# A change to a kernel

A Trainium2 kernel in raw Bass. Each change is traced through the code before it is run; then its result is given, and at the end why.

## The inputs

From the reference program:

~~~python
D_MODEL = 1024
BATCH = 1
SEQ = 1024
DEPTH = 2
GRID_W = 64
CTX_LEN = 256
EPS = 1e-6
F_GROUPS = 4
F_GDIM = 64
F_WIDTH = F_GROUPS * F_GDIM
NA_HEADS = 8
HEAD_DIM = 64
NA_WIDTH = NA_HEADS * HEAD_DIM
NA_WIN_R = 8
NA_WIN_C = 16
ATTN_SCALE = HEAD_DIM ** -0.5
ROPE_BASE = 10000.0
ROPE_HALF = HEAD_DIM // 2
ROPE_PER_AXIS = HEAD_DIM // 4
CONV_WIDTH = 256
CONV_K = 3
N_BRANCH = 3
COL_F = 0
COL_Q = COL_F + F_WIDTH
COL_K = COL_Q + NA_WIDTH
COL_V = COL_K + NA_WIDTH
COL_CX = COL_V + NA_WIDTH
COL_CB = COL_CX + CONV_WIDTH
COL_CC = COL_CB + CONV_WIDTH
COL_G = COL_CC + CONV_WIDTH
IN_WIDTH = COL_G + N_BRANCH * D_MODEL
N_EXPERTS = 16
N_GROUPS = 4
EXPERTS_PER_GROUP = N_EXPERTS // N_GROUPS
TOPK_GROUPS = 1
TOP_K = 2
D_EXPERT = 512
MOE_BLOCK = 128
kernel_name = 'hybrid_fourier_na_conv_grouped_moe_dit'
_drawn_inputs = setup_inputs
def setup_inputs(seed: int = 0) -> dict:
    key = jax.random.key(seed)
    ks = jax.random.split(key, 24)
    D = D_MODEL
    def nrm(k, shape, scale):
        return jax.random.normal(k, shape, jnp.float32) * scale
    return {
        'x': nrm(ks[0], (BATCH, SEQ, D), 1.0),
        'c': nrm(ks[1], (BATCH, D), 1.0),
        'ctx': nrm(ks[2], (BATCH, CTX_LEN, D), 1.0),
        'c_ctx': nrm(ks[3], (D,), 1.0),
        'ada_w': nrm(ks[4], (DEPTH, D, 6 * D), 0.5 * D ** -0.5),
        'ada_b': nrm(ks[5], (DEPTH, 6 * D), 0.02),
        'norm1_g': 1.0 + nrm(ks[6], (DEPTH, D), 0.05),
        'w_in': nrm(ks[7], (DEPTH, D, IN_WIDTH), D ** -0.5),
        'qn_g': 1.0 + nrm(ks[8], (DEPTH, HEAD_DIM), 0.05),
        'kn_g': 1.0 + nrm(ks[9], (DEPTH, HEAD_DIM), 0.05),
        'rpb': nrm(ks[10], (DEPTH, NA_HEADS, 2 * NA_WIN_R - 1, 2 * NA_WIN_C - 1), 0.2),
        'conv_w': nrm(ks[11], (DEPTH, CONV_K, CONV_WIDTH), CONV_K ** -0.5),
        'w_f': nrm(ks[12], (DEPTH, F_WIDTH, D), F_WIDTH ** -0.5),
        'w_na': nrm(ks[13], (DEPTH, NA_WIDTH, D), NA_WIDTH ** -0.5),
        'w_cv': nrm(ks[14], (DEPTH, CONV_WIDTH, D), CONV_WIDTH ** -0.5),
        'w_o': nrm(ks[15], (DEPTH, D, D), D ** -0.5),
        'norm2_g': 1.0 + nrm(ks[16], (DEPTH, D), 0.05),
        'router_w': nrm(ks[17], (D, N_EXPERTS), D ** -0.5),
        'router_b': nrm(ks[18], (N_EXPERTS,), 0.01),
        'w1': nrm(ks[19], (DEPTH, N_EXPERTS, D, D_EXPERT), D ** -0.5),
        'w3': nrm(ks[20], (DEPTH, N_EXPERTS, D, D_EXPERT), D ** -0.5),
        'w2': nrm(ks[21], (DEPTH, N_EXPERTS, D_EXPERT, D), D_EXPERT ** -0.5),
    }
def setup_inputs(seed=0):
    import zlib
    import numpy as np
    out = dict(_drawn_inputs(seed))
    spreads = {}
    factors = {'qn_g': 5.909, 'kn_g': 5.512, 'rpb': 6.499}
    for name, (base, spread) in spreads.items():
        noise = np.random.default_rng([zlib.crc32(name.encode()), seed]).standard_normal(out[name].shape)
        drawn = base * np.exp(spread * noise) if base else spread * noise
        out[name] = __import__('jax').numpy.asarray(drawn.astype(out[name].dtype))
    for name, factor in factors.items():
        out[name] = (out[name] * factor).astype(out[name].dtype)
    return out
~~~

## The kernel

This version passes the check below. Parts that the changes do not touch are left out, as marked.

~~~python
import concourse.bass as bass
from concourse import mybir
from contextlib import ExitStack
import numpy as np
F32 = mybir.dt.float32
F32R = mybir.dt.float32r
I32 = mybir.dt.int32
ALU = mybir.AluOpType
ACT = mybir.ActivationFunctionType
AX = mybir.AxisListType
P = 128
D = 1024
# ... lines 13 to 20 left out
NT = (SEQ + CTX) // P
# ... lines 22 to 57 left out
A_X = 0
A_H = A_X + NT * D
A_ATT = A_H + NT * D
# ... lines 61 to 68 left out
    def __init__(self, sem, base=0):
        self.sem, self.base, self.n = sem, base, 0
# ... lines 71 to 76 left out
def hybrid_backbone(nc, a, out):
    with ExitStack() as es:
        def sb(name, shape, dt=F32):
            return es.enter_context(nc.sbuf_tensor(name, shape, dt))
        wide = [es.enter_context(nc.psum_tensor(f"wide{i}", [P, 1024], F32)) for i in range(2)]
        banks = [w[:, 512 * i:512 * i + 512] for w in wide for i in range(2)]
# ... lines 83 to 89 left out
        ident = sb("ident", [P, P])
# ... lines 91 to 93 left out
        state = dict(
            nc=nc, a=a, out=out, banks=banks, wide=wide, vec=vec, mod=mod, scale1=scale1, ident=ident, eps=eps_col,
# ... lines 96 to 111 left out
        def sem(name):
            n = names["used"]
            names["used"] += 1
            assert n < STAGE_SEMS
            return stage_semaphores.enter_context(
                nc.semaphore(f"{name}_{names['stage']}", num=sets[names["stage"] % 2][n]))
# ... lines 118 to 130 left out
        def place(at, *dims, dtype=F32):
            skip = at % 8
            start, n = at - skip, int(np.prod(dims)) + skip
            assert start + n <= ARENA
            if (start, n, dtype) not in placed:
                kind = "part" if dtype == F32R else "place"
                placed[start, n, dtype] = nc.alloc_sbuf_tensor_at(f"{kind}_{start}_{n}", [P, n], dtype,
                                                                  offset=arena_base + 4 * start)
            return shaped(placed[start, n, dtype][:, skip:n], dims)
# ... lines 140 to 142 left out
        state["sem"], state["place"], state["clear_last"] = sem, place, clear_last
# ... lines 144 to 159 left out
PLAN_BEFORE = 97
# ... lines 161 to 168 left out
RT_TOTAL = RT_ROW + 1
# ... lines 170 to 173 left out
def keep_turning(s, pe, bank, count):
    for _ in range(count):
        pe.matmul(bank[:, 0:P], s["ident"][:], s["ident"][:], start=True, stop=True)
# ... lines 177 to 180 left out
def apart(eng, passed):
    eng.sem_inc(passed, 1)
class Modulations:
    CH = 12
    def __init__(self, s, first, count, weights, rows, order=None):
        self.s, self.weights, self.rows = s, weights, rows
        self.chunks = order or range(first, first + count)
        sem = s["sem"]
        self.loaded = [sem(f"ada_w_loaded_{i}") for i in range(len(weights))]
        self.product, self.copied = sem("mod_product"), sem("mod_rows_copied")
        self.turned, self.kept = sem("mod_turned"), sem("mod_kept")
# ... lines 192 to 215 left out
            dve.tensor_copy(self.rows[32 * j:32 * j + 2], self.s["banks"][6][32 * j:32 * j + 2, :])\
# ... lines 217 to 225 left out
    def keep(self, dve, i):
        layer, chunk = divmod(self.chunks[i], self.CH)
        dve.wait_ge(self.turned, i + 1)
        at = V_ADAB + layer * 48 + 4 * chunk
        dve.tensor_tensor(self.s["mod"][:, layer, 4 * chunk:4 * chunk + 4, :],
                          self.s["banks"][7][:, 0:8].rearrange("p (t w) -> p t w", w=2),
                          self.s["vec"][:, at:at + 4].unsqueeze(2).broadcast_to([P, 4, 2]), ALU.add)\
            .then_inc(self.kept, 1)
FIRST_CHUNKS = 4
CONV_CHUNKS = 2
GATE_CHUNKS = 2 * Modulations.CH - FIRST_CHUNKS - CONV_CHUNKS
# ... lines 237 to 244 left out
def arrive_and_project(s, layer, last):
    nc, sem, place, part, vec, mod, banks = (s[k] for k in ("nc", "sem", "place", "part", "vec", "mod", "banks"))
    HI, LO, U = part(A_H, NT, KD, P), part(A_X, NT, KD, P), place(A_U, NT, F_WIDTH)
    X, XN = place(A_H, NT, D), place(A_X, NT, D)
# ... lines 249 to 251 left out
    at = A_ATT
# ... lines 253 to 265 left out
    at = A_ATT + 26624
# ... lines 267 to 320 left out
    with nc.Block() as block:
        @block.sync
        def _(sp):
            s["clear_last"](sp)
            if layer == 0:
                def load_x(t):
                    rows = s["a"]["x"][0][t * P:(t + 1) * P] if t < NTX else \
                        s["a"]["ctx"][0][(t - NTX) * P:(t - NTX + 1) * P]
                    sp.dma_start(X[:, t], rows).then_inc(s_x[t], 16)
# ... lines 330 to 346 left out
            else:
# ... lines 348 to 350 left out
                for t in range(NT):
# ... lines 352 to 354 left out
                    if t == 3:
                        for q in range(NTX, NT):
                            sp.dma_start(X[:, q], s["x_rows"][q * P:(q + 1) * P]).then_inc(s_x[q], 16)
# ... lines 358 to 379 left out
        def _(pe):
# ... lines 381 to 383 left out
            def turn(t):
# ... lines 385 to 389 left out
                for h in range(2):
                    for j in range(4):
                        mm = pe.transpose(banks[4 + 2 * (t % 2) + h][:, j * P:(j + 1) * P],
                                          XN[:, t, (4 * h + j) * P:(4 * h + j + 1) * P], s["ident"][:])
# ... lines 394 to 479 left out
        def _(act):
# ... lines 481 to 489 left out
            def measure(t):
                if layer:
                    act.wait_ge(s_up, t + 1)
                    act.dma_start(s["x_rows"][t * P:(t + 1) * P], X[:, t]).then_inc(s_xst[t % 4], 16)
# ... lines 494 to 499 left out
                act.activation(to, X[:, t], ACT.Square, accum_out=sq[:, t:t + 1]).then_inc(s_x2, 1)
# ... lines 501 to 520 left out
            if layer == 0:
# ... lines 522 to 526 left out
                act.dma_start(s["ident"][:], s["a"]["consts"][:, C_ID:C_ID + P]).then_inc(s_small, 16)
# ... lines 528 to 591 left out
        def _(dve):
# ... lines 593 to 596 left out
            def update(t):
# ... lines 598 to 603 left out
                dve.tensor_tensor(X[:, t], X[:, t], XN[:, t], ALU.add).then_inc(s_up, 1)
            def scale(t):
# ... lines 606 to 610 left out
                dve.scalar_tensor_tensor(XN[:, t], X[:, t], rstd[:, t:t + 1], gain[w], ALU.mult, ALU.mult)\
                    .then_inc(s_a, 1)
            def norm(t):
# ... lines 614 to 617 left out
                dve.tensor_tensor(XN[:, t], XN[:, t], shift[w], ALU.add).then_inc(s_xn, 1)
# ... lines 619 to 627 left out
            if layer == 0:
# ... lines 629 to 651 left out
                dve.tensor_tensor(XN[:, 0], XN[:, 0], shift[0], ALU.add).then_inc(s_xn, 1)
# ... lines 653 to 684 left out
            for m, (c, t) in enumerate(second):
# ... lines 686 to 696 left out
                dve.tensor_reduce(ssum[:, b], sqb[b].rearrange("p (h d) -> p h d", d=HD), AX.X,
                                  ALU.add).then_inc(s_ss, 1)
# ... lines 699 to 716 left out
        def _(pool):
# ... lines 718 to 720 left out
            for m, (c, t) in enumerate(second):
# ... lines 722 to 733 left out
                if t < NTX:
                    rots += 2
                    pool.wait_ge(s_rot, rots)
                    pool.tensor_tensor(res[r], res[r], rot[b], ALU.add).then_inc(s_res, 1)
                else:
                    pool.sem_inc(s_res, 1)
# ... lines 740 to 750 left out
def conv_branch(s, layer, last):
    nc, sem, place, vec, banks = s["nc"], s["sem"], s["place"], s["vec"], s["banks"]
# ... lines 753 to 760 left out
    at = A_ATT + 4096 + 512
# ... lines 762 to 768 left out
    if layer == 0:
        ada = Modulations(s, FIRST_CHUNKS, CONV_CHUNKS, [place(A_ATT, KD, 512)],
# ... lines 771 to 784 left out
    with nc.Block() as block:
        @block.sync
        def _(sp):
            s["clear_last"](sp)
            if layer == 0:
                for i in range(CONV_CHUNKS):
                    ada.load(sp, i)
# ... lines 792 to 795 left out
            if layer == 0:
                sp.wait_ge(ada.product, CONV_CHUNKS)
# ... lines 798 to 801 left out
        def _(pe):
            turn = None
            for n, (j, (t0, tn, _)) in enumerate(work):
# ... lines 805 to 809 left out
                for q in range(3):
# ... lines 811 to 818 left out
                    if turn is not None:
                        ada.turn(pe, turn)
                        turn = None
                    if 3 * n + q in ada_at:
                        turn = ada_at[3 * n + q]
                        ada.multiply(pe, turn)
            if layer == 0:
                pe.wait_ge(ada.kept, CONV_CHUNKS)
# ... lines 827 to 845 left out
        def _(dve):
# ... lines 847 to 851 left out
            if layer == 0:
                ada.clear_rows(dve)
            keep = None
            done = Count(s_y)
            for n, (j, (t0, tn, off)) in enumerate(work):
                for q in range(3):
                    if q == 2:
                        dve.wait_ge(s_x, n + 1)
                        multiplied(dve, n, 2)
                        if n == NW:
                            dve.wait_ge(s_y, done.now())
                        dve.tensor_tensor(u[:, off + t0:off + t0 + tn], banks[3 * (n % 2) + 2][:, 0:tn],
                                          xc[n % 2][:, 0:tn], ALU.mult).then_inc(s_u, 1)
                    if keep is not None:
                        ada.keep(dve, keep)
                        keep = None
                    if 3 * n + q in ada_at:
                        keep = ada_at[3 * n + q]
                        ada.copy(dve, keep)
# ... lines 871 to 873 left out
                for t0, tn, off in segs:
                    w = [vec[:, V_CONV + layer * 6 + j * 3 + i:V_CONV + layer * 6 + j * 3 + i + 1] for i in range(3)]
                    yy = y[:, t0:t0 + tn]
                    if done.n:
                        dve.wait_ge(s_y, done.now())
                    done.up(dve.tensor_scalar(yy, u[:, off:off + tn], w[0], None, ALU.mult))
                    for i in (1, 2):
                        dve.wait_ge(s_y, done.now())
                        done.up(dve.scalar_tensor_tensor(yy, u[:, off + i:off + i + tn], w[i], yy,
                                                         ALU.mult, ALU.add))
                    dve.wait_ge(s_y, done.now())
                    dve.wait_ge(s_g, n + 1)
                    done.up(dve.tensor_tensor(YC[:, j, t0:t0 + tn], yy, YC[:, j, t0:t0 + tn], ALU.mult))
            if layer == 0:
                dve.wait_ge(ada.kept, CONV_CHUNKS)
            dve.wait_ge(s_y, done.now())
def fourier_branch(s, layer, last):
    nc, sem, place, banks = s["nc"], s["sem"], s["place"], s["banks"]
    U, FT = place(A_U, NT, F_WIDTH), place(A_FT, 2, TOK)
    H = SEQ // 2
    at = A_R
# ... lines 895 to 901 left out
    at = A_R + 16384
# ... lines 903 to 908 left out
    with nc.Block() as block:
# ... lines 910 to 971 left out
        def _(dve):
            for ct in range(2):
                dve.wait_ge(s_fm, ct + 1)
                dve.wait_ge(s_odd, ct + 1)
                dve.tensor_tensor(FT[:, ct, 0:H], banks[4 + 2 * ct][:, 0:H], odd[ct], ALU.add).then_inc(s_f, 1)
# ... lines 977 to 986 left out
    place = s["place"]
# ... lines 988 to 1000 left out
    to = attention_inputs(s)[2][(pair * 6 + k) % 3]
# ... lines 1002 to 1004 left out
def attention(s, layer, last):
    nc, sem, place, banks, wide, ident = s["nc"], s["sem"], s["place"], s["banks"], s["wide"], s["ident"]
    ATT = place(A_ATT, PAIRS, TOK)
    at = A_R
# ... lines 1009 to 1018 left out
    at = A_QK + 2 * TOK + 3 * BIAS_SLOT
# ... lines 1020 to 1062 left out
    with nc.Block() as block:
        @block.sync
        def _(sp):
# ... lines 1066 to 1086 left out
            sp.sem_inc(s_q, 16 * NQD)
            sp.sem_inc(s_k, 16)
            sp.sem_inc(s_bias[0], 32)
# ... lines 1090 to 1112 left out
        def _(pe):
            def turn(pair, half):
# ... lines 1115 to 1121 left out
                for bank, src, of in ((0, qs, q_tiles), (2, ks, k_tiles)):
                    for i, t in enumerate(of):
                        mm = pe.transpose(banks[bank + i // 4][:, i % 4 * P:(i % 4 + 1) * P], src[:, t], ident[:])
                    if of:
                        mm.then_inc(s_kt, 1)
                    else:
                        pe.sem_inc(s_kt, 1)
# ... lines 1129 to 1148 left out
            def turn_probs(n):
                k = KEYS // P if local(n) else CTX // P
                for h in range(2):
# ... lines 1152 to 1154 left out
                    for m in range(min(k, 4)):
                        mm = pe.transpose(banks[4 + h][:, m * P:(m + 1) * P], pr[n % 2][h][:, m * P:(m + 1) * P],
                                          ident[:])
                    mm.then_inc(s_t[h], 1)
            def turn_rest(n):
# ... lines 1160 to 1163 left out
                if k > 4:
                    for h in range(2):
                        pe.transpose(banks[6][:, h * P:(h + 1) * P], pr[n % 2][h][:, 4 * P:5 * P], ident[:])
                ri = st[n % 4][:, 6:8].unsqueeze(2).broadcast_to([P, 2, 64])
                for h in range(2):
                    mm = pe.matmul(banks[6][64 * h:64 * h + 64, 2 * P:3 * P], ri[:, h], ident[:], start=True, stop=True)
# ... lines 1170 to 1185 left out
            done, turns = 0, 0
            for step, (what, i, half) in enumerate(steps):
# ... lines 1188 to 1190 left out
                if done:
                    pe.wait_ge(s_bi, 2 * done)
# ... lines 1193 to 1200 left out
                done += 1
# ... lines 1202 to 1214 left out
        def _(dve):
# ... lines 1216 to 1221 left out
            def add_bias(n):
# ... lines 1223 to 1228 left out
                for h in range(2):
# ... lines 1230 to 1236 left out
                    dve.tensor_tensor_reduce(out=pr[n % 2][h][:, 0:w], in0=wide[h][:, 0:w], in1=to_add, scale=1.0,
                                             scalar=-3e38, op0=ALU.add, op1=ALU.max,
# ... lines 1239 to 1285 left out
        def _(act):
            def copy_queries(pair, half, turns):
# ... lines 1288 to 1290 left out
                elif last:
                    act.sem_inc(s_qc, 1)
# ... lines 1293 to 1327 left out
def load_gate_weights(s, sp, layer, chunk, q, loaded):
    at, n = q * KD + sum(BRANCH_KS[:q]), KD + BRANCH_KS[q]
    sp.dma_start(s["place"](GATE_W_AT[q], n, P), s["a"]["w_gates"][layer, bass.ds(chunk, 1), :, at:at + n]
# ... lines 1331 to 1333 left out
def gates_and_merge(s, layer, last):
    nc, sem, place, banks, part = s["nc"], s["sem"], s["place"], s["banks"], s["part"]
# ... lines 1336 to 1339 left out
    at = A_R + KD * TOK
    wb = [place(GATE_W_AT[q], KD + branches[q][1], P) for q in range(3)]
    wlo = [part(GATE_W_AT[q], KD, P) for q in range(3)]
    whi = [part(at + 4608 + q * 1024, KD, P) for q in range(3)]
    at += 4608 + 3072
    whole = 2 if last else 0
    if last:
        tail = NTX * D
        src_hi = [part(A_R + KD * SEQ, 2, SEQ), (part(A_H + tail, 2, SEQ), part(A_X + tail, 2, SEQ))]
        src_lo = [part(A_FT, 2, TOK), part(A_ATT, PAIRS, TOK)]
        bhi = [part(A_ATT, PAIRS, TOK)[:, 0:1, SEQ:TOK], part(A_ATT, PAIRS, TOK)[:, 1:3, SEQ:TOK]]
        blo = [part(GATE_W_AT[q], KD + branches[q][1], P)[:, KD:] for q in range(2)]
        s_shi, s_slo, s_bhi, s_blo = sem("branches_hi"), sem("branches_lo"), sem("branch_weights_hi"), \
            sem("branch_weights_lo")
    sg = [place(at + i * 512, 512) for i in range(2)]
    prod = [place(at + 1024 + i * 512, 512) for i in range(2)]
    spans = [(0, 512), (512, 512)] + ([] if last else [(1024, 256)])
    NS = len(spans)
    s_w = [sem(f"gate_w_loaded_{q}") for q in range(3)]
    s_whi, s_wlo = sem("weights_hi"), sem("weights_lo")
    s_gm, s_bm, s_sg, s_pr, s_mg = sem("gate_product"), sem("branch_product"), sem("gate_ready"), sem("gated"), sem("merged")
    s_pool, s_wo = sem("gpsimd_passed"), sem("w_o_loaded")
    s_zero, s_fill = sem("zeros"), sem("slots_filled")
    zeros = place(ARENA - D, D)
# ... lines 1364 to 1375 stand in the diff
        return src_hi[0][:, k] if q == 0 else src_hi[1][k // 2][:, k % 2]
    def pairs_of(x):
        return x.rearrange("p (a b) n -> p a (b n)", b=2)
    def first_ada(i, b, q):
        return i * 3 + (3 * b + q + FIRST_CHUNKS + CONV_CHUNKS)
    def ada_steps(i, b, q, n):
        return i * 48 + (48 * b + 16 * q + n + 1)
    def chunks(eng, body, between=None):
        with eng.Fori(0, KD - 3, 2) as i:
            for b in range(2):
                body(i, b, False, ada)
        if between is not None:
            between()
        for b in range(2):
            body(KD - 2, b, b == 1, False)
    with nc.Block() as block:
        @block.sync
        def _(sp):
            s["clear_last"](sp)
            sp.sem_inc(s_w[0], 16)
            sp.sem_inc(s_w[2], 16)
            load_gate_weights(s, sp, layer, 0, 1, s_w[1])
            with sp.Fori(1, KD, 1) as i:
                for q in range(3):
# ... lines 1400 to 1413 left out
        def _(pe):
            pe.sem_inc(s_bm, U)
            def body(i, b, final, modulate):
                for n, (q, span) in enumerate(work):
                    t0, tn = spans[span]
                    src, ks = branches[q]
                    if span == 0:
                        pe.wait_ge(s_w[q], i * 16 + (b * 16 + 16))
                        pe.wait_ge(s_whi, i * 3 + (b * 3 + q + 1))
                        pe.wait_ge(s_wlo, i * 3 + (b * 3 + q + 1))
                    pe.wait_ge(s_pr, i * U + (b * U + n + 1))
                    for k in range(KD):
                        mm = split_product(pe, by_tile(banks[2 * (n % 3)][:, 0:tn]), (whi[q][:, k, :], wlo[q][:, k, :]),
                                           (tiles_of(HI, k, t0, tn), tiles_of(LO, k, t0, tn)), k == 0, k == KD - 1)
                    mm.then_inc(s_gm, 1)
                    if q < whole:
                        if span == 0:
                            pe.wait_ge(s_slo, (2, 6)[q])
                            pe.wait_ge(s_blo, i * 2 + (b * 2 + q + 1))
                        for k in range(ks):
                            mm = split_product(pe, banks[2 * (n % 3) + 1][:, 0:tn],
                                               (bhi[q][:, k // 2, k % 2 * P:k % 2 * P + P], blo[q][:, k]),
                                               (high(q, k)[:, t0:t0 + tn], src_lo[q][:, k, t0:t0 + tn]),
                                               k == 0, k == ks - 1)
                    for k in range(ks if q >= whole else 0):
                        mm = pe.matmul(banks[2 * (n % 3) + 1][:, 0:tn], wb[q][:, KD + k, :], src[:, k, t0:t0 + tn],
                                       start=k == 0, stop=k == ks - 1)
# ... lines 1441 to 1454 stand in the diff
            def round_weights(i, q):
                act.wait_ge(s_w[q], i * 16 + 16)
                act.activation(whi[q], wb[q][:, 0:KD], ACT.Copy).then_inc(s_whi, 1)
                if q < whole:
                    act.activation(bhi[q], pairs_of(wb[q][:, KD:]), ACT.Copy).then_inc(s_bhi, 1)
            def load_piece(i, b, q, p):
                act.wait_ge(s_ac, ada_steps(i, b, q, max(4 * p - 4, 0)))
                act.dma_start(pieces[p % 2], ada_w[bass.ds(first_ada(i, b, q), 1), :, 2 * p:2 * p + 2]
                              .rearrange("o p k n -> p (o k) n")).then_inc(s_pl[p % 2], 16)
            def body(i, b, final, modulate):
                for n, (q, span) in enumerate(work):
                    tn, m = spans[span][1], b * U + n
                    if modulate and n == 0 and b == 0:
                        load_piece(i, b, q, 0)
                        load_piece(i, b, q, 1)
                    if span == 0 and not (final and q == 2):
                        round_weights(i + (b + (q + 1) // 3), (q + 1) % 3)
                    act.wait_ge(s_gm, i * U + (m + 1))
                    act.wait_ge(s_pr, i * U + (m + 2))
                    act.activation(sg[m % 2][:, 0:tn], banks[2 * (n % 3)][:, 0:tn], ACT.Sigmoid).then_inc(s_sg, 1)
                    if modulate and span == 0:
                        load_piece(i, b, q, 2)
                        load_piece(i, b, q, 3)
                    if modulate and span == 1 and (b, q) != (1, 2):
                        for p in range(2):
                            act.wait_ge(s_ac, ada_steps(i, b, q, 12 + 4 * p))
                            load_piece(i, b + (q + 1) // 3, (q + 1) % 3, p)
            round_weights(0, 0)
            for q in range(whole):
                for k in range(branches[q][1]):
                    act.activation(high(q, k), branches[q][0][:, k, 0:SEQ], ACT.Copy).then_inc(s_shi, 1)
            chunks(act, body)
        @block.vector
        def _(dve):
            def leave_weights(i, q):
                dve.wait_ge(s_whi, i * 3 + (q + 1))
                dve.tensor_tensor(wlo[q], wb[q][:, 0:KD], whi[q].bitcast(F32), ALU.subtract).then_inc(s_wlo, 1)
                if q < whole:
                    dve.wait_ge(s_bhi, i * 2 + (q + 1))
                    dve.tensor_tensor(pairs_of(blo[q]), pairs_of(wb[q][:, KD:]), bhi[q].bitcast(F32), ALU.subtract)\
                        .then_inc(s_blo, 1)
            def add_piece(i, b, q, p):
                dve.wait_ge(s_pl[p % 2], i * 96 + (96 * b + 32 * q + 16 * (p // 2) + 16))
                for kk in range(2):
                    for w in range(2):
                        n = 4 * p + 2 * kk + w
                        col = s["silu"][:, 2 * p + kk, w:w + 1]
                        if n >= 2:
                            dve.wait_ge(s_ac, ada_steps(i, b, q, n - 1))
                            dve.scalar_tensor_tensor(sums[:, w], pieces[p % 2][:, kk], col, sums[:, w], ALU.mult, ALU.add)\
                                .then_inc(s_ac, 1)
# ... lines 1506 to 1513 stand in the diff
                for n, (q, span) in enumerate(work):
                    (t0, tn), m = spans[span], b * U + n
                    if span == 0 and not (final and q == 2):
                        leave_weights(i + (b + (q + 1) // 3), (q + 1) % 3)
                    if modulate and span < 2:
                        add_piece(i, b, q, 2 * span)
                        add_piece(i, b, q, 2 * span + 1)
                    dve.wait_ge(s_sg, i * U + (m + 1))
                    dve.wait_ge(s_bm, i * U + (m + U + 1))
                    if q == 0:
                        to = MERGED[:, bass.ds(i + b, 1), t0:t0 + tn].rearrange("p o n -> p (o n)")
                    else:
                        c = b * 2 * NS + n - NS
                        to = prod[c % 2][:, 0:tn]
                        dve.wait_ge(s_mg, i * (2 * NS) + (c + 1))
                    dve.tensor_tensor(to, banks[2 * (n % 3) + 1][:, 0:tn], sg[m % 2][:, 0:tn], ALU.mult)\
                        .then_inc(s_pr, 1)
                    if modulate and span == 2:
                        keep_mods(i, b, q)
# ... lines 1533 to 1539 stand in the diff
                    dve.wait_ge(s_shi, 2 * q + k + 1)
                    dve.tensor_tensor(src_lo[q][:, k, 0:SEQ], branches[q][0][:, k, 0:SEQ], high(q, k).bitcast(F32),
# ... lines 1542 to 1548 stand in the diff
                if ada:
                    pool.wait_ge(s_sum, GATE_CHUNKS)
                pool.memset(zeros, 0.0).then_inc(s_zero, 1)
            def body(i, b, final, modulate):
                for n, (q, span) in enumerate(work):
                    if q == 0:
                        continue
                    t0, tn = spans[span]
                    c = b * 2 * NS + n - NS
                    pool.wait_ge(s_pr, i * U + (b * U + n + 4))
                    pool.wait_ge(s_mg, i * (2 * NS) + (c + 2))
                    to = MERGED[:, bass.ds(i + b, 1), t0:t0 + tn].rearrange("p o n -> p (o n)")
                    apart(pool, s_pool)
                    pool.tensor_tensor(to, to, prod[c % 2][:, 0:tn], ALU.add).then_inc(s_mg, 1)
            pool.sem_inc(s_mg, 2)
            chunks(pool, body, clear)
            pool.wait_ge(s_mg, 2 + KD * NS * 2)
def broadcast_columns(s, pe, columns, bank):
    for j, col in enumerate(columns):
        mm = pe.matmul(bank[:, j * P:(j + 1) * P], col.broadcast_to([P, P]), s["ident"][:], start=True, stop=True)
    return mm
def mix_and_route(s, layer, last):
    nc, sem, place, vec, mod, banks, part = (s[k] for k in ("nc", "sem", "place", "vec", "mod", "banks", "part"))
    NQ = NTX if last else NT
    NW = 1 if last else 2
    MERGED, MLO, MHI = merged_rows(s, last), part(A_R, KD, SEQ if last else TOK), part(A_H, NT, KD, P)
    at = A_R + KD * TOK
    wo = [place(A_ATT, KD, 512), place(at, KD, 512)]
    wlo = [part(A_ATT, KD, 512), part(at, KD, 512)]
    whi = [part(A_ATT + 4096, KD, 512), part(at + 4096, KD, 512)]
    g1 = place(A_ATT + 8192, 2, D)
    X, H2 = [place(i * D, D) for i in range(3)], [place((3 + i) * D, D) for i in range(3)]
    mul, add = place(6 * D, 2, D), place(8 * D, 2, D)
    HT2 = [place(A_H + t * D, KD, P) for t in range(NQ)]
    junk = [place(A_H + t * D, D) for t in range(NQ)]
    at = A_R + KD * TOK + 8192
# ... lines 1585 to 1588 left out
    ones = place(at + KD * EXP + RT_TOTAL, P)
# ... lines 1590 to 1595 left out
        at, size = free[0], int(np.prod(dims))
# ... lines 1597 to 1605 left out
    nb, acc, nbr, cmp, cols, before = cell(8), cell(EXP), cell(EXP), cell(EXP), cell(8), cell(EXP)
# ... lines 1607 to 1612 left out
    s_b, s_bc, s_sh, s_mul, s_one = sem("mod_rows"), sem("mod_rows_copied"), sem("scale2"), sem("scale2_gain"), \
        sem("ones")
# ... lines 1615 to 1633 left out
    with nc.Block() as block:
        @block.sync
        def _(sp):
            s["clear_last"](sp)
            def load_x(t):
# ... lines 1639 to 1642 left out
                sp.dma_start(X[t % 3], rows).then_inc(s_xl[t % 3], 16)
# ... lines 1644 to 1654 left out
            for t in range(NQ):
# ... lines 1656 to 1665 left out
                sp.dma_start(to[t * P:(t + 1) * P], X[t % 3]).then_inc(s_xst[t % 3], 16)
# ... lines 1667 to 1683 left out
        def _(pe):
# ... lines 1685 to 1705 left out
            def turn(t):
# ... lines 1707 to 1711 left out
                for h in range(2):
                    if t == NQ - 1 and h:
                        pe.wait_ge(s_h2, NQ + 1)
                    for j in range(4):
                        mm = pe.transpose(banks[4 + h][:, j * P:(j + 1) * P],
                                          H2[t % 3][:, (4 * h + j) * P:(4 * h + j + 1) * P], s["ident"][:])
# ... lines 1718 to 1729 left out
            def rank(p):
                if p == 0:
                    pe.wait_ge(s_one, 1)
# ... lines 1733 to 1738 left out
                pe.matmul(banks[7][:, EXP:2 * EXP], ones, M[p % 2][:, 0], start=False, stop=False)
                pe.matmul(banks[7][:, 0:2 * EXP].rearrange("p (t e) -> p t e", e=EXP), ones,
# ... lines 1741 to 1769 left out
            pe.matmul(banks[6][0:EXP, 32:33], MS[(NQ // 2 - 1) % 2], ones[:, 0:1], start=True, stop=True).then_inc(s_cnt, 1)
# ... lines 1771 to 1775 left out
            for j in range(2):
                mm = pe.matmul(banks[5][0:1, j * P:(j + 1) * P], cols[:, j:j + 1], s["ident"][:], start=True, stop=True)
# ... lines 1778 to 1780 left out
        def _(act):
# ... lines 1782 to 1798 left out
            def square_half(h):
                t, cs = NQ - 1, slice(h * 512, (h + 1) * 512)
                act.wait_ge(s_x, order(t, h) + 1)
                act.activation(junk[t - 1 + h][:, cs], X[t % 3][:, cs], ACT.Square, accum_out=sqh[:, h:h + 1]).then_inc(s_sq, 1)
# ... lines 1803 to 1816 left out
            def norm(t):
                act.wait_ge(s_x, updated(t))
                act.activation(junk[t], X[t % 3], ACT.Square, accum_out=sq[:, t:t + 1]).then_inc(s_sq, 1)
# ... lines 1820 to 1822 left out
            def copy_rows(n):
                v, w, h = broadcasts[n]
                act.wait_ge(s_b, n + 1)
                act.activation((g1, mul, add)[v][:, w, h * 512:(h + 1) * 512], banks[4 + n % 4][:], ACT.Copy)\
# ... lines 1827 to 1851 left out
        def _(dve):
# ... lines 1853 to 1860 left out
            def update(t, h):
# ... lines 1862 to 1869 left out
                dve.tensor_tensor(X[t % 3][:, cs], X[t % 3][:, cs], tmp[n % 2], ALU.add).then_inc(s_x, 1)
            def norm(t):
# ... lines 1872 to 1879 left out
                for h in range(parts):
                    cs = slice(h * D // parts, (h + 1) * D // parts)
                    dve.scalar_tensor_tensor(H2[t % 3][:, cs], X[t % 3][:, cs], rstd[:, t:t + 1], mul[:, w, cs],
                                             ALU.mult, ALU.mult).then_inc(s_a, 1)
                    dve.wait_ge(s_a, t + h + 1)
                    dve.tensor_tensor(H2[t % 3][:, cs], H2[t % 3][:, cs], add[:, w, cs], ALU.add).then_inc(s_h2, 1)
            def per_tile(x, n):
                return x.unsqueeze(2).broadcast_to([P, 2, n])
            def mark_groups(p):
                Sc = S[p % 2]
                dve.wait_ge(s_sg, p + 1)
                do(dve.tensor_tensor(SB, Sc, vec[:, V_RB:V_RB + EXP].unsqueeze(1).broadcast_to([P, 2, EXP]), ALU.add))
                g = SB.rearrange("p t (g e) -> p (t g) e", e=4)
                do(dve.tensor_tensor(hi, g[:, :, 0:2], g[:, :, 2:4], ALU.max))
                do(dve.tensor_tensor(both, g[:, :, 0:2], g[:, :, 2:4], ALU.add))
                do(dve.tensor_tensor(top, hi[:, :, 0], hi[:, :, 1], ALU.add))
# ... lines 1896 to 1898 left out
                do(dve.tensor_reduce(one, top2, AX.X, ALU.max))
                do(dve.tensor_tensor(mark2, top2, per_tile(one, 4), ALU.is_equal))
                do(dve.tensor_tensor(mark2, mark2, desc[:, 0:4].unsqueeze(1).broadcast_to([P, 2, 4]), ALU.mult))
                do(dve.tensor_reduce(one, mark2, AX.X, ALU.max))
                do(dve.tensor_tensor(mark2, mark2, per_tile(one, 4), ALU.not_equal))
                do(dve.scalar_tensor_tensor(g, mark.unsqueeze(2).broadcast_to([P, 8, 4]), NEG, g, ALU.mult, ALU.add))
            def choose(p):
                to = OH[p % 2]
                for j in range(2):
                    chosen = to[:, j].rearrange("p (t e) -> p t e", e=EXP)
                    do(dve.tensor_reduce(one, SB, AX.X, ALU.max))
                    do(dve.tensor_tensor(T1, SB, per_tile(one, EXP), ALU.is_equal))
                    do(dve.tensor_tensor(T1, T1, desc.unsqueeze(1).broadcast_to([P, 2, EXP]), ALU.mult))
                    do(dve.tensor_reduce(one, T1, AX.X, ALU.max))
                    do(dve.tensor_tensor(chosen, T1, per_tile(one, EXP), ALU.is_equal))
                    if j == 0:
                        do(dve.scalar_tensor_tensor(SB, chosen, 2 * NEG, SB, ALU.mult, ALU.add))
                if p >= 2:
                    dve.wait_ge(s_pp, p - 1)
                dve.tensor_tensor(M[p % 2].rearrange("p t e -> p (t e)"), to[:, 0], to[:, 1], ALU.add).then_inc(s_m, 1)
            def weigh(p):
# ... lines 1920 to 1922 left out
                do(dve.tensor_reduce(wd.rearrange("p j t -> p (j t)"), T2.rearrange("p j (t e) -> p (j t) e", e=EXP),
                                     AX.X, ALU.add))
                do(dve.tensor_tensor(fd[:, 0], wd[:, 0], wd[:, 1], ALU.add))
# ... lines 1926 to 1932 left out
                do(dve.tensor_tensor(MS[p % 2], MS[(p + 1) % 2], M[p % 2][:, 0], ALU.add))
                dve.tensor_tensor(MS[p % 2], MS[p % 2], M[p % 2][:, 1], ALU.add).then_inc(s_ms, 1)
            def locate(p):
                dve.wait_ge(s_pp, p + 1)
                dve.tensor_tensor(SB, banks[7][:, 0:2 * EXP].rearrange("p (t e) -> p t e", e=EXP),
                                  start.unsqueeze(1).broadcast_to([P, 2, EXP]), ALU.add).then_inc(s_rk, 1)
# ... lines 1939 to 1941 left out
                do(dve.tensor_reduce(fd.rearrange("p j t -> p (j t)"), T2.rearrange("p j (t e) -> p (j t) e", e=EXP),
                                     AX.X, ALU.add))
                dve.wait_ge(s_wt, p + 1)
                dve.tensor_copy(dest[:, :, 2 * p:2 * p + 2], fd).then_inc(s_dest, 1)
            dve.tensor_scalar(sc2, mod[:, layer, CM:CM + KD, :], 1.0, None, ALU.add).then_inc(s_sh, 1)
            dve.memset(ones, 1.0).then_inc(s_one, 1)
# ... lines 1948 to 1985 left out
            dve.tensor_reduce(nb[0:EXP, 0:1], SB[0:EXP, 0, 0:NT], AX.X, ALU.add).then_inc(s_nb, 1)
# ... lines 1987 to 1990 left out
            do(dve.tensor_scalar(nbr, nbr, -1.0, float(CAP // P), ALU.mult, ALU.add))
            do(dve.tensor_scalar(cmp, acc, row, None, ALU.is_le))
            do(dve.tensor_reduce(cols[:, 2:3], cmp, AX.X, ALU.add))
            do(dve.tensor_scalar(T1[:, 0], acc, acc[:, EXP - 1:EXP], None, ALU.is_lt))
            do(dve.tensor_reduce(cols[:, 3:4], T1[:, 0], AX.X, ALU.add))
            do(dve.tensor_tensor(T1[:, 0], cmp, nbr, ALU.mult))
            do(dve.tensor_reduce(cols[:, 4:5], T1[:, 0], AX.X, ALU.add))
            do(dve.tensor_tensor(cols[:, 0:1], cols[:, 2:3], cols[:, 3:4], ALU.min))
            dve.tensor_scalar(cols[:, 1:2], cols[:, 4:5], row, float(EXP * CAP // P), ALU.add, ALU.min)\
                .then_inc(s_cols, 1)
            do(dve.tensor_scalar(before, acc, acc[:, EXP - 1:EXP], 2.0, ALU.is_equal, ALU.mult))
            do(dve.tensor_tensor(before, before, acc, ALU.add))
# ... lines 2003 to 2010 left out
        def _(pool):
# ... lines 2012 to 2016 left out
            def send(t):
                pool.wait_ge(s_dest, t // 2 + 1)
                for j in range(2):
                    pool.indirect_dma_start(
                        out=s["slot_info"], out_offset=bass.IndirectOffsetOnAxis(dest[:, j, t:t + 1], 0),
# ... lines 2022 to 2032 left out
def experts(s, layer, last):
    nc, sem, place, banks, part, vec = (s[k] for k in ("nc", "sem", "place", "banks", "part", "vec"))
    MAXB = ((SEQ if last else TOK) * 2 + EXP * (P - 1)) // P
# ... lines 2036 to 2039 left out
    at = 0
# ... lines 2041 to 2051 left out
    ident = s["ident"]
# ... lines 2053 to 2083 left out
    def block_start(eng, n):
        return eng.value_load(plan[0:1, bass.ds(n + PLAN_START, 1)], min_val=0, max_val=EXP * CAP // P) * P
    with nc.Block() as block:
        @block.sync
        def _(sp):
            s["clear_last"](sp)
            for b in range(2):
                sp.sem_inc(s_w2[b], 16)
            def load_w2(e):
                sp.dma_start(w2[:, e % 2], s["a"]["w2"][layer, e]).then_inc(s_w2[e % 2], 16)
            for e in range(EXP):
# ... lines 2095 to 2100 left out
                for i in range(PIECES):
                    if loaded_ahead(e, i):
                        sp.sem_inc(s_w13[b][i], 16)
# ... lines 2104 to 2111 left out
                if e == 1:
                    sp.sem_inc(s_w2[0], 16)
# ... lines 2114 to 2119 left out
            if not last:
                done = sp.value_load(plan[0:1, PLAN_BEFORE + EXP:PLAN_BEFORE + EXP + 1], min_val=0, max_val=MAXB + 2)
            if not last:
                for s_product in (s_h1, s_h3):
                    sp.wait_ge(s_product, done + 1)
# ... lines 2125 to 2131 left out
                sp.wait_ge(s_y, done * 2 + 2)
                sp.sem_inc(s_room, 1)
# ... lines 2134 to 2139 left out
        def _(pe):
            pe.sem_inc(s_h1, 1)
            pe.sem_inc(s_h3, 1)
            pe.sem_inc(s_y, 2)
            def turn_slots(half, b, n):
# ... lines 2145 to 2147 left out
                for j in range(4):
                    mm = pe.transpose(banks[half][:, j * P:(j + 1) * P],
                                      xb[b][:, (4 * half + j) * P:(4 * half + j + 1) * P], ident[:])
                mm.then_inc(s_tx, 1)
            def up(a, b, e, slot):
                for k in range(KD):
                    if k % PK == 0:
                        pe.wait_ge(s_split, e * PIECES + ((a * KD + k) // PK + 2 * PIECES + 1))
                    mm = split_product(pe, banks[2 + a][:], (xhi[b][:, k, :], xlo[b][:, k, :]),
                                       [w[:, bass.ds(slot, 1), a * KD + k, :].rearrange("p o n -> p (o n)")
# ... lines 2158 to 2175 left out
            def turn_gated(r, b):
                pe.wait_ge(s_g, r * 2 + (b + 2))
                pe.wait_ge(s_gc, r * 2 + (b + 1))
                for j in range(4):
                    mm = pe.transpose(banks[4][:, j * P:(j + 1) * P], gl[:, j * P:(j + 1) * P], ident[:])
                mm.then_inc(s_tg, 1)
            def down(r, b, e):
# ... lines 2183 to 2187 left out
                for h in range(2):
                    pe.wait_ge(s_yc, r * 4 + (2 * b + h + 1))
                    for k in range(4):
                        mm = pe.matmul(banks[6 + h][:], gt[:, k, :],
                                       w2[:, bass.ds(slot, 1), k, h * 512:(h + 1) * 512]
                                       .rearrange("p o n -> p (o n)"), start=k == 0, stop=k == 3)
                    mm.then_inc(s_y, 1)
            def body(r):
                experts_of = [pe.value_load(plan[0:1, bass.ds(r * 2 + (b + PLAN_EXPERT), 1)], min_val=0, max_val=EXP - 1)
# ... lines 2197 to 2210 left out
            e = pe.value_load(plan[0:1, bass.ds(R * 2 + PLAN_EXPERT, 1)], min_val=0, max_val=EXP - 1)
# ... lines 2212 to 2216 left out
            pe.sem_inc(s_h1, 2)
            pe.sem_inc(s_h3, 2)
            pe.sem_inc(s_y, 4)
# ... lines 2220 to 2229 left out
        def _(act):
            def load_tokens(to, n, loaded):
                act.dma_start(to[:], s["slot_info"][bass.ds(block_start(act, n), P)]).then_inc(loaded, 16)
# ... lines 2233 to 2236 left out
            act.sem_inc(s_sl, 1)
            act.sem_inc(s_gc, 1)
            act.sem_inc(s_3c, 1)
            act.sem_inc(s_yc, 2)
            act.sem_inc(s_xh, 4)
            act.sem_inc(s_tg, 1)
# ... lines 2243 to 2307 left out
        def _(dve):
            dve.sem_inc(s_split, 2 * PIECES)
# ... lines 2310 to 2337 left out
            if not last:
# ... lines 2339 to 2350 left out
                dve.tensor_scalar(s["scale1"][:], s["mod"][:, layer + 1, KD:2 * KD, :], 1.0, None, ALU.add)\
# ... lines 2352 to 2356 left out
        def _(pool):
            pool.sem_inc(s_g, 1)
            pool.sem_inc(s_xl, 2)
# ... lines 2360 to 2368 left out
            def gather_rows(b):
                pool.indirect_dma_start(out=xb[b], out_offset=None, in_=s["h2_rows"],
                                        in_offset=bass.IndirectOffsetOnAxis(togather[b][:, 0:1], 0))\
# ... lines 2372 to 2375 left out
            def add_rows(b):
                pool.indirect_dma_start(out=s["out"][0] if last else s["acc"],
                                        out_offset=bass.IndirectOffsetOnAxis(toadd[b][:, 0:1], 0),
                                        in_=yb[b], in_offset=None, compute_op=ALU.add).then_inc(s_add, 16)
# ... lines 2380 to 2423 left out
    s_go = s["sem"]("adds_passed")
# ... lines 2425 to 2459 left out
def _routing():
    r = np.zeros((P, RT_TOTAL), np.float32)
    r[:, RT_TRI:RT_TRI + P] = np.triu(np.ones((P, P)), 1)
# ... lines 2463 to 2466 left out
    r[0:EXP, RT_UPTO:RT_UPTO + EXP] = np.triu(np.ones((EXP, EXP)))
# ... lines 2468 to 2523 left out
    data = dict(
        x=arr("x"), ctx=arr("ctx"), vectors=vectors, consts=consts, routing=routing, info_rows=info_rows, info_empty=info_empty, trig=trig, dft=dft,
        ada_w=arr("ada_w").reshape(DEPTH, KD, P, 12, 512).transpose(0, 3, 2, 1, 4),
        w_rows=np.concatenate(rows, 2), w_conv=w_conv.reshape(DEPTH, P, 2, KD, 3 * P),
        w_gates=np.concatenate(parts, 3), bias=bias,
        w_o=arr("w_o").reshape(DEPTH, KD, P, 2, 512).transpose(0, 3, 2, 1, 4),
# ... lines 2530 to 2543 left out
~~~

## The check

Each version is built for the chip and then run in the instruction-level simulator with its race detector on. The run must end, and the outputs must be finite and agree with the reference within bounds. A version can fail by a data race, a semaphore race, a deadlock, NaN or inf, wrong values, a read of memory that it has not written, or a refusal by the build. The simulator fills memory that was never written with NaN and refuses most reads of bytes that still belong to an earlier tile.

## Change 1, to the kernel above

~~~diff
--- before.py
+++ after.py
@@ -1364,12 +1364,12 @@
     ada = layer == 0
     pieces = [place(A_R + 6 * TOK + b * D, 2, 512) for b in range(2)]
     sums = place(at + 2048, 2, 512)
-    ones = place(at + 2048 + D, 8)
+    totals = place(at + 2048 + D, 2, 4)
     ada_w = s["a"]["ada_w"].rearrange("l c p k n -> (l c) p k n")
     mods = s["mod"][:].rearrange("p l c w -> p (l c) w")
     if ada:
         s_pl = [sem(f"ada_w_loaded_{b}") for b in range(2)]
-        s_ac, s_sum, s_keep, s_one = sem("ada_sums"), sem("mod_columns"), sem("mod_kept"), sem("ones")
+        s_ac, s_sum, s_keep, s_tot = sem("ada_sums"), sem("mod_rows_turned"), sem("mod_kept"), sem("mod_columns")
     U = 3 * NS
     work = [(q, span) for q in range(3) for span in range(NS)]
     def high(q, k):
@@ -1441,14 +1441,13 @@
                     mm.then_inc(s_bm, 1)
                     if modulate and span == 2:
                         pe.wait_ge(s_ac, ada_steps(i, b, q, 16))
-                        for j in range(4):
-                            for w in range(2):
-                                mm = pe.matmul(banks[6][:, 2 * j + w:2 * j + w + 1], sums[:, w, j * P:(j + 1) * P],
-                                               ones[:, 0:1], start=True, stop=True)
+                        pe.wait_ge(s_keep, i * 3 + (b * 3 + q + 1))
+                        for w in range(2):
+                            for j in range(4):
+                                mm = pe.transpose(banks[6 + w][:, j * P:(j + 1) * P], sums[:, w, j * P:(j + 1) * P],
+                                                  s["ident"][:])
                         mm.then_inc(s_sum, 1)
             keep_turning(s, pe, banks[0], 10)
-            if ada:
-                pe.wait_ge(s_one, 1)
             chunks(pe, body)
         @block.scalar
         def _(act):
@@ -1506,8 +1505,13 @@
                         else:
                             dve.tensor_scalar(sums[:, w], pieces[p % 2][:, kk], col, None, ALU.mult).then_inc(s_ac, 1)
             def keep_mods(i, b, q):
-                dve.wait_ge(s_sum, i * 3 + (3 * b + q + 1))
-                dve.tensor_tensor(mods[:, bass.ds(first_ada(i, b, q) * 4, 4)], banks[6][:, 0:8].rearrange("p (t w) -> p t w", w=2),
+                done = i * 3 + (3 * b + q + 1)
+                dve.wait_ge(s_sum, done)
+                for w in range(2):
+                    dve.tensor_reduce(totals[:, w], banks[6 + w].rearrange("p (t n) -> p t n", n=P), AX.X, ALU.add)\
+                        .then_inc(s_tot, 1)
+                dve.wait_ge(s_tot, i * 6 + (6 * b + 2 * q + 2))
+                dve.tensor_tensor(mods[:, bass.ds(first_ada(i, b, q) * 4, 4)], totals.rearrange("p w t -> p t w"),
                                   s["vec"][:, bass.ds(first_ada(i, b, q) * 4 + V_ADAB, 4)].unsqueeze(2)
                                   .broadcast_to([P, 4, 2]), ALU.add).then_inc(s_keep, 1)
             def body(i, b, final, modulate):
@@ -1533,7 +1537,7 @@
             dve.sem_inc(s_pr, 3)
             if ada:
                 dve.sem_inc(s_ac, 1)
-                dve.memset(ones, 1.0).then_inc(s_one, 1)
+                dve.sem_inc(s_keep, 1)
             leave_weights(0, 0)
             for q in range(whole):
                 for k in range(branches[q][1]):
@@ -1542,7 +1546,7 @@
                                       ALU.subtract).then_inc(s_slo, 1)
             chunks(dve, body)
             if ada:
-                dve.wait_ge(s_keep, GATE_CHUNKS)
+                dve.wait_ge(s_keep, GATE_CHUNKS + 1)
         @block.gpsimd
         def _(pool):
             def clear():
~~~

### Trace

1. The hunks in order.
 - Hunk 1: `ones` (8 columns at `at + 2048 + D`) becomes `totals` [P, 2, 4] at the same offset. `s_one` becomes `s_tot`, and the string "mod_columns" moves to it.
 - Hunk 2 (PE): eight N=1 matmuls into `banks[6][:, 0:8]` become eight fp32 transposes into `banks[6]` and `banks[7]`, preceded by a wait on `s_keep`. The `s_one` wait goes.
 - Hunk 3 (DVE `keep_mods`): two reductions PSUM to `totals` with `s_tot`, a wait, then the bias add reads `totals`.
 - Hunk 4: the memset of `ones` goes, and `dve.sem_inc(s_keep, 1)` comes.
 - Hunk 5: the final wait becomes `GATE_CHUNKS + 1`.

2. Arithmetic. A transpose gives `banks[6+w][n, j*P+p] = sums[p, w, j*P+n]`. The reduction over the inner 128 gives `totals[n, w, j]`, the sum over p. `totals.rearrange("p w t -> p t w")` is [P, 4, 2], matching the destination and the bias broadcast. The old matmul against ones gave the same column sums, so the values agree.

3. Operands. `sums[:, w, j*P:(j+1)*P]` is 128x128 fp32 and the output is fp32, with four blocks filling one 2 KiB bank. Each reduction has one PSUM input and an SBUF output, which VectorE may do. `banks[6 + w].rearrange` is applied without `[:]`. How banks 4 to 7 are made is left out, so whether each element is already a slice cannot be read.

4. Banks. The stage's products use `2 * (n % 3)` and that plus one, so 0 to 5; `keep_turning` uses 0. Do PE writes to 6 and 7 meet DVE reads? `keep_mods` waits `s_sum >= done`, incremented by the last transpose (w=1, j=3), and matmuls complete in program order. The reverse direction rests on the new wait: PE for chunk c (from 0) waits `s_keep >= c + 1`. With the initial 1, that requires c finished keeps. A keep finishes only after `s_tot` confirms both reductions. The banks are free by then.

5. `s_keep` by hand, KD = 8. `Fori(0, 5, 2)` gives i = 0, 2, 4. First trip: i=0, b=0, q=0 waits 1, met by the `sem_inc`; q=1 waits 2; b=1, q=2 waits 6. Middle: i=2, b=0, q=0 waits 7. Last: i=4, b=1, q=2 waits 12+3+2+1 = 18. Keeps number 18 = 24 - 4 - 2, so the final value is 19, as the last wait asks. No later increment can meet an earlier wait, since each keep itself needs the next `s_sum`.

6. `s_tot`: i=0, b=0, q=0 waits 2; i=2 starts at 12+2 = 14, after six chunks of two; the last is 24+6+4+2 = 36 = 18*2. Both reductions have landed before the add reads `totals`, which is the same-engine read-after-write that VectorE's automatic DRAIN after each op does not protect.

7. `totals` from one chunk to the next. Could chunk c+1's reduction overwrite what chunk c's add still reads? The reduction follows `s_sum >= c+2`, whose transposes followed PE's wait for `s_keep`, incremented by that add. This is ordered.

8. Reuse of `sums`. The next chunk's `tensor_scalar` writes `sums` after `keep_mods` has waited for `s_sum`, so after the transposes read. PE reads after `s_ac >= ada_steps(i, b, q, 16)`, with 16 steps added in spans 0 and 1.

9. Deadlock. PE at span 2 of chunk c waits for DVE's keep c-1, which needs only the already issued transposes of c-1. DVE's keep c needs PE's transposes c, which need `s_ac` from spans 0 and 1, earlier on DVE. No cycle appears.

10. Names. The printed uses of `ones` and `s_one` in this function are all removed. The semaphore count is unchanged. With `last`, `ada` is false and none of the new instructions run.

11. Who else depends on the meaning of `s_sum`? GpSimd's `clear`: `pool.wait_ge(s_sum, GATE_CHUNKS)`, then `pool.memset(zeros, 0.0)`. Before the change, `s_sum` at 18 meant PE had made its last read of both `sums` and `ones`; nobody touched that scratch afterwards. Now `s_sum` at 18 is exactly when DVE begins chunk 17's reductions into `totals` and the add that reads them. Do `zeros` and `totals` share bytes?

12. Addresses, in floats. `at` is A_R + KD*TOK + 7680 = A_R + 17920. `sg` takes 17920 to 18944, `prod` up to 19968, `sums` 19968 to 20992, `totals` 20992 to 21000 past A_R. `pieces` lie at A_R + 7680 to A_R + 9728, in the rows of MERGED not yet written. `zeros` is the last 1024 of the arena, [ARENA - 1024, ARENA). ARENA and A_R are left out, so the overlap cannot be totalled.

13. The guard narrows it. It is taken only `if ada`, and waits for PE's last ada read; the only ada buffers PE read were `sums` and `ones`. The wait has a purpose only if `zeros` overlaps one of them. `place` asserts that `totals` ends at or below ARENA. If `zeros` begins anywhere below the end of `sums`, it runs to ARENA and so contains all eight columns of `totals`; if it overlapped only `ones`, it overlaps `totals` again, wholly or partly. Either case of overlap reaches `totals`.

14. Is there any other order between the memset and DVE's last keep? GpSimd reaches `clear` after chunk i=4, b=1. Its last body wait there is on `s_pr`, which DVE increments before `keep_mods(4, 1, 2)`. Nothing in `clear` waits `s_keep` or `s_tot`. After `s_sum` = 18, DVE runs two reductions and an add while GpSimd writes zeros: write against write, and write against read. On an unlucky timing the last gate chunk becomes zeros plus bias, but the missing order exists on every schedule.

15. Weighing. Counts, banks, layout and same-engine orders close. What stays open is the memset of `zeros`, released by a semaphore that no longer marks the end of the scratch's use. It rests on an overlap inferred from the guard. A race detector would be expected to report GpSimd's memset against DVE's accesses of `totals`. Wrong values would be secondary, and a refusal over `banks[6 + w].rearrange` is a small possibility. The forecast is a data race.

Verdict before the run: it fails with a data race (chance of passing: 14 in 100).

### Result

The version read memory that it had not written, or went out of bounds.

~~~text
RuntimeError: Attempt to read data for sbuf tensor place_51712_8_6113 (id: 125) accessed memory that's potentially conflicting with
  - place_50880_1024_6110 (line 137, 
~~~

## Trying a fix

Steps 11 to 14 found it. The message's `place_51712_8` is `totals`; `place_50880_1024`, allocated at line 137, is `zeros`, so all eight columns overlap. The message is cut after that line number. `clear` must wait for the last keep, after which `totals` is dead.

~~~diff
--- before.py
+++ after.py
@@ -1552,5 +1552,5 @@
             def clear():
                 if ada:
-                    pool.wait_ge(s_sum, GATE_CHUNKS)
+                    pool.wait_ge(s_keep, GATE_CHUNKS + 1)
                 pool.memset(zeros, 0.0).then_inc(s_zero, 1)
             def body(i, b, final, modulate):
~~~

The initial 1 plus 18 keeps gives 19, so the memset follows the add that reads `totals`, and through `s_sum` the transposes that read `sums`. The 18th keep waits on nothing that GpSimd does after `clear`, so no deadlock appears, and no increment of `s_keep` is left uncounted. No space or semaphore is added. The remaining risk is a fault later in the run, hidden by the stop; a pass is likely. Chance of passing: 90 in 100.

The patched version passed the check.

The run confirms that the wait on `s_keep` at 19 clears the refusal, that it deadlocks nothing and that no second fault was hidden; the patched version was not run on a chip. The patch cures the fault, because the memset now follows the last read of `totals`. It gives up the overlap of GpSimd's memset with the last keep, which was the race itself, and no part of the change.

## Why change 1 failed

The deciding rule is in the check's text: the simulator refuses most reads of bytes that still belong to an earlier tile. In the kernel before the change, `s_sum` at 18 marked PE's last read of `sums` and `ones`, so the scratch was dead before the memset. A chip would be harmed too (not run): the Trainium skill's architecture page calls unsynchronised concurrent access to the same memory a real hazard, and the last chunk of modulations could become zeros plus bias.

The trace in hindsight. Steps 11 to 14 reached the real cause, and the run of the patched version bears it out. The overlap that step 13 inferred from the guard is there.

Step 15 went wrong in choosing the class: "A race detector would be expected to report GpSimd's memset against DVE's accesses". It assumed, without checking, that the race detector would speak first, although `zeros` and `totals` are two separate `place` tensors over the same bytes and the check also tests whose bytes are read.

Following one order would have shown the other outcome. The reductions write `totals`, the memset takes the bytes under the name `zeros`, and the `dve.tensor_tensor` of `keep_mods` reads them as `totals`. Step 14 listed "write against read" but did not carry it to that refusal.

Step 14 also misnamed GpSimd's last body wait. After the wait on `s_pr` comes `pool.wait_ge(s_mg, i * (2 * NS) + (c + 2))`, which GpSimd's own increments meet, so the conclusion that no order exists still holds. The counts 18, 19 and 36 recount correctly.

To carry over. When a change adds a later consumer after a semaphore that another engine takes as the end of a scratch buffer's use, recheck every wait on that semaphore. Where the buffers are separate tensors over the same bytes, follow write, overwrite and read in turn, since the ownership check may fire before a race report.
